# A change to a kernel

A Trainium2 kernel in Tile for eight cores. Each change is traced through the code before it is run; then its result is given, and at the end why.

## The inputs

From the reference program:

~~~python
D_MODEL = 2048
BATCH = 1
SEQ = 256
DEPTH = 2
N_MIXERS = 4
DEEPNORM_ALPHA = (2.0 * DEPTH) ** 0.25
DEEPNORM_BETA = (8.0 * DEPTH) ** -0.25
LN_EPS = 1e-5
D_FF = 4 * D_MODEL
NEG_INF = -1e30
LRU_WIDTH = D_MODEL
LRU_BLOCKS = 8
LRU_BLOCK_W = LRU_WIDTH // LRU_BLOCKS
CONV_WIDTH = 4
LRU_C = 8.0
ATTN_HEAD_DIM = 128
ATTN_HEADS = D_MODEL // ATTN_HEAD_DIM
MOBA_BLOCK = 256
MOBA_TOPK = 3
MOBA_Q_CHUNK = 16
ROPE_THETA = 500000.0
ROPE_DIM = ATTN_HEAD_DIM // 4
RWKV_HEAD_DIM = 64
RWKV_HEADS = D_MODEL // RWKV_HEAD_DIM
RWKV_DECAY_LORA = 96
RWKV_AAA_LORA = 96
RWKV_GATE_LORA = 256
RWKV_LNX_EPS = 64e-5
POOL_WINDOWS = (2, 4, 8, 16)
POOL_GROUPS = len(POOL_WINDOWS)
POOL_GROUP_W = D_MODEL // POOL_GROUPS
kernel_name = "hybrid_rglru_moba_rwkv7_pool_deepnorm"
~~~

The reference program's inputs, by name, type and shape, before any split over the cores:

~~~text
x: bfloat16 [1, 256, 2048]
ln_g: bfloat16 [2, 2, 2048]
ln_b: bfloat16 [2, 2, 2048]
mlp_w1: bfloat16 [2, 2048, 8192]
mlp_w2: bfloat16 [2, 8192, 2048]
rg_w_in: bfloat16 [1, 2048, 4096]
rg_conv_w: bfloat16 [1, 4, 2048]
rg_conv_b: bfloat16 [1, 2048]
rg_gate_a_w: bfloat16 [1, 8, 256, 256]
rg_gate_a_b: bfloat16 [1, 8, 256]
rg_gate_x_w: bfloat16 [1, 8, 256, 256]
rg_gate_x_b: bfloat16 [1, 8, 256]
rg_lambda: bfloat16 [1, 2048]
rg_w_out: bfloat16 [1, 2048, 2048]
moba_w_qkv: bfloat16 [1, 2048, 6144]
moba_w_out: bfloat16 [1, 2048, 2048]
rwkv_mu: bfloat16 [0, 6, 2048]
rwkv_w_rkv: bfloat16 [0, 3, 2048, 2048]
rwkv_w0: bfloat16 [0, 2048]
rwkv_w_w1: bfloat16 [0, 2048, 96]
rwkv_w_w2: bfloat16 [0, 96, 2048]
rwkv_a0: bfloat16 [0, 2048]
rwkv_a_w1: bfloat16 [0, 2048, 96]
rwkv_a_w2: bfloat16 [0, 96, 2048]
rwkv_g_w1: bfloat16 [0, 2048, 256]
rwkv_g_w2: bfloat16 [0, 256, 2048]
rwkv_k_k: bfloat16 [0, 2048]
rwkv_k_a: bfloat16 [0, 2048]
rwkv_r_k: bfloat16 [0, 32, 64]
rwkv_lnx_g: bfloat16 [0, 2048]
rwkv_lnx_b: bfloat16 [0, 2048]
rwkv_w_out: bfloat16 [0, 2048, 2048]
pool_w: bfloat16 [0, 4, 512, 512]
pool_scale: bfloat16 [0, 2048]
~~~

## The kernel

This version passes the check below.

~~~python
import numpy as np
import ml_dtypes
from contextlib import ExitStack
from concourse import mybir, bass
F32 = mybir.dt.float32
BF = mybir.dt.bfloat16
AF = mybir.ActivationFunctionType
OP = mybir.AluOpType
AX = mybir.AxisListType
M8 = ("core_a", "core_b", "hbm")
D = 2048
ALPHA = 4.0 ** 0.25
EPS = 1e-5
GR = [list(range(8))]
T = 256
NX = 30
def input_shard_spec():
    return {
        "x": (None, None, M8),
        "mlp_w1": (None, None, M8),
        "mlp_w2": (None, M8, None),
        "rg_conv_w": (None, None, M8),
        "rg_conv_b": (None, M8),
        "rg_gate_a_w": (None, M8, None, None),
        "rg_gate_a_b": (None, M8, None),
        "rg_gate_x_w": (None, M8, None, None),
        "rg_gate_x_b": (None, M8, None),
        "rg_lambda": (None, M8),
        "rg_w_out": (None, None, M8),
        "moba_w_out": (None, None, M8),
        "ln_g": (None, None, M8),
        "ln_b": (None, None, M8),
    }
def _consts():
    bf = np.zeros((128, 128 + 128 + 32), np.float32)
    bf[:, :128] = np.eye(128)
    i = np.arange(128)
    bf[:, 128:256] = np.where(i[None, :] <= i[:, None], 0.0, -1e30)
    for m in range(32):
        bf[(m + 16) % 32, 256 + m] = 1.0
    pos = np.arange(T, dtype=np.float32)
    inv = (np.float32(500000.0) ** (-np.arange(0, 32, 2, dtype=np.float32) / np.float32(32))).astype(np.float32)
    ang = (pos[:, None] * inv[None, :]).astype(np.float32)
    c, s = np.cos(ang).T, np.sin(ang).T
    f = np.zeros((32, 512), np.float32)
    f[:16, :T] = c
    f[16:, :T] = c
    f[:16, T:] = -s
    f[16:, T:] = s
    return bf.astype(ml_dtypes.bfloat16), f
def kernel(tc, ins, outs):
    nc = tc.nc
    ET = mybir.EngineType
    with tc.manual_schedule(engines={ET.PE, ET.Activation, ET.DVE, ET.Pool, ET.SP}):
        _body(tc, nc, ins, outs)
def _run(gen, hooks):
    for i, _ in enumerate(gen):
        for f in hooks.get(i, ()):
            f()
def _body(tc, nc, ins, outs):
    V, S, G, PE = nc.vector, nc.scalar, nc.gpsimd, nc.tensor
    out = outs[0]
    es = ExitStack()
    cpool = es.enter_context(tc.sbuf_pool(name="cst", bufs=1))
    wpool = es.enter_context(tc.sbuf_pool(name="wts", bufs=8))
    wk = es.enter_context(tc.sbuf_pool(name="wk", bufs=2))
    est = ExitStack()
    erl = est.enter_context(tc.sbuf_pool(name="erl", bufs=1))
    acc = es.enter_context(tc.psum_pool(name="acc", bufs=4))
    tps = es.enter_context(tc.psum_pool(name="tps", bufs=1))
    H = (0, 1)
    def e1(shape, dt, name):
        return erl.tile(shape, dt, name=name)
    def t1(shape, dt, name):
        return cpool.tile(shape, dt, name=name)
    def tpt(shape, dt=BF):
        return tps.tile(shape, dt, name="tp", bufs=2)
    def stt(shape, dt=F32):
        return tps.tile(shape, dt, name="st", bufs=2)
    def acct(shape, dt=F32):
        return acc.tile(shape, dt, name="acc")
    bfc, fc = _consts()
    bfc_d = nc.inline_tensor(bfc, name="bfc")
    fc_d = nc.inline_tensor(fc, name="fc")
    RX = {}
    for l in range(2):
        for h in range(2):
            RX["y", l, h] = t1([128, 8, 2, 128], BF, f"yall{l}{h}")
            RX["yr", l, h] = t1([128, 8, 256], BF, f"yr{l}{h}")
            for s_ in range(2):
                if (l, s_) == (1, 1):
                    RX["st", l, s_, h] = t1([128, 8, 6], F32, f"st8{l}{s_}{h}")
                    RX["fin", h] = t1([128, 8, 256], BF, f"fin{h}")
                    continue
                RX["z", l, s_, h] = t1([128, 8, 2, 130], BF, f"zall{l}{s_}{h}")
                RX["st", l, s_, h] = t1([8, 256], F32, f"st8{l}{s_}{h}")
    cc = es.enter_context(tc.collective(replica_groups=GR, shared_outs=[v[:] for v in RX.values()], sems=NX))
    nx = [0]
    def xch(dst, src, pattern, kind, acq=None):
        sem = cc.sems[nx[0]]
        nx[0] += 1
        inc = cc.remote_dma_broadcast_einops(dst, src, remote_sem=sem, **{kind: pattern})
        cc.wait_inc(sem, inc, acquire=[dst if acq is None else acq])
    DEP = mybir.DependencyInfo(mybir.DependencyClass.Sync, mybir.DependencyReason.DATA)
    hist = []
    KD = 4
    def wload(dst, src, after=None):
        i = nc.sync.dma_start(out=dst, in_=src)
        if after is not None:
            tc.add_manual_dep(i.ins, after.ins.name, DEP, reason="pace")
        if len(hist) >= KD:
            tc.add_manual_dep(i.ins, hist[-KD].ins.name, DEP, reason="pace")
        hist.append(i)
    xo_in = e1([128, 2, 256], BF, "xo_in")
    pid = nc.sync.partition_id()
    prm = e1([128, 128], BF, "prm")
    V.memset(prm[:], 0.0)
    cb = t1([128, 288], BF, "cb")
    nc.scalar.dma_start(out=cb[:], in_=bfc_d[:, :])
    nc.scalar.dma_start(out=xo_in[:], in_=ins["x"][0].rearrange("(h p) c -> p h c", p=128))
    ident = cb[:, 0:128]
    maskneg = cb[:, 128:256]
    rot = cb[:, 256:288]
    row = 0
    ptab = {}
    def flat(name):
        ap = ins[name]
        return ap[tuple([slice(None)] * len(ap.shape))].flatten()
    for name, n in (("rg_conv_w", 8), ("rg_lambda", 2), ("rg_conv_b", 2), ("rg_gate_a_b", 2), ("rg_gate_x_b", 2)):
        (nc.scalar if row < 10 else G).dma_start(out=prm[row:row + n, :], in_=flat(name).rearrange("(r p) -> r p", p=128))
        ptab[name] = row
        row += n
    S.preload_act_table_set("natural_log_exp_and_others")
    win = ins["rg_w_in"][0].rearrange("(k p) c -> p k c", p=128)
    wu = wpool.tile([128, 16, 256], BF, name="w")
    def wu_load(j):
        wload(wu[:, 4 * j:4 * j + 4, :], win[:, 4 * j:4 * j + 4, bass.ds(pid * 256 + 2048, 256)])
    for j in range(4):
        wu_load(j)
    jw = t1([128, 512], BF, "jw")
    V.memset(jw[:], 0.0)
    identf = t1([128, 128], F32, "identf")
    ones = t1([128, 1], BF, "ones")
    V.memset(ones[:], 1.0)
    ones8 = t1([8, 128], F32, "ones8")
    V.memset(ones8[:], 1.0)
    cst = t1([128, 2], F32, "cstc")
    V.memset(cst[:, 0:1], 1e-18)
    V.memset(cst[:, 1:2], float(np.log(0.5)))
    us = e1([128, 2, T + 4], BF, "us")
    V.memset(us[:, :, 0:4], 0.0)
    def warm(n):
        junk = tpt([128, 512], F32)
        for _ in range(n):
            PE.matmul(junk[:], jw[:, 0:128], jw[:], start=True, stop=True)
    xT = [RX["yr", 1, h] for h in H]
    xTo = [e1([128, 256], BF, f"xTo{h}") for h in H]
    xtp = []
    warm(4)
    for h in H:
        tp = tpt([128, 256])
        for kk in range(2):
            PE.transpose(tp[:, kk * 128:(kk + 1) * 128], xo_in[:, h, kk * 128:(kk + 1) * 128], ident)
        V.tensor_copy(xTo[h][:], tp[:])
        xtp.append(tp)
        if h == 0:
            xch(xT[h][:], xTo[h][:], "R p f -> S p R f", "repeat")
    xo = t1([128, 2, T], F32, "xo")
    for h in H:
        V.tensor_scalar(xo[:, :, h * 128:(h + 1) * 128], xtp[h][:].rearrange("p (a t) -> p a t", a=2), ALPHA, None, OP.mult)
    prm2 = e1([16, 128], BF, "prm2")
    G.dma_start(out=prm2[0:8, :], in_=flat("ln_g").rearrange("(r p) -> r p", p=128))
    G.dma_start(out=prm2[8:16, :], in_=flat("ln_b").rearrange("(r p) -> r p", p=128))
    gbs = t1([2, 256], BF, "gbs")
    G.dma_start(out=gbs[0:1, :], in_=ins["ln_g"][1, 1:2, :])
    G.dma_start(out=gbs[1:2, :], in_=ins["ln_b"][1, 1:2, :])
    xch(xT[1][:], xTo[1][:], "R p f -> S p R f", "repeat")
    xtrig = cc.last_trigger
    wga = e1([128, 2, 256], BF, "wga")
    wgx = e1([128, 2, 256], BF, "wgx")
    wload(wga[:], ins["rg_gate_a_w"][0, 0].rearrange("(k p) c -> p k c", p=128), after=xtrig)
    wload(wgx[:], ins["rg_gate_x_w"][0, 0].rearrange("(k p) c -> p k c", p=128))
    wg = wpool.tile([128, 16, 256], BF, name="w")
    for j in range(4):
        wload(wg[:, 4 * j:4 * j + 4, :], win[:, 4 * j:4 * j + 4, bass.ds(pid * 256, 256)])
    def load_wo(ap):
        w = wpool.tile([128, 16, 256], BF, name="w")
        r = ap.rearrange("(k p) c -> p k c", p=128)
        for j in range(4):
            wload(w[:, 4 * j:4 * j + 4, :], r[:, 4 * j:4 * j + 4, :])
        return w
    def w1_pieces(l, w, j, i0, i1, after=None):
        r = ins["mlp_w1"][l].rearrange("(k p) c -> p k c", p=128)
        for i in range(i0, i1):
            wload(w[:, 4 * i:4 * i + 4, :], r[:, 4 * i:4 * i + 4, 256 * j:256 * j + 256], after=after)
            after = None
    def load_w1(l, chunks=range(4), after=None):
        ws = []
        for j in chunks:
            w = wpool.tile([128, 16, 256], BF, name="w")
            w1_pieces(l, w, j, 0, 4, after)
            after = None
            ws.append(w)
        return ws
    def load_w2(l, after=None):
        r = ins["mlp_w2"][l].rearrange("(k p) c -> p k c", p=128)
        ws = []
        for j in range(4):
            w = wpool.tile([128, 8, 512], BF, name="w")
            for i in range(4):
                wload(w[:, 2 * i:2 * i + 2, :], r[:, 2 * i:2 * i + 2, 512 * j:512 * j + 512], after=after)
                after = None
            ws.append(w)
        return ws
    def load_qkv():
        r = ins["moba_w_qkv"][0].rearrange("(k p) c -> p k c", p=128)
        ws = []
        for j in range(3):
            w = wpool.tile([128, 16, 256], BF, name="w")
            for i in range(4):
                wload(w[:, 4 * i:4 * i + 4, :], r[:, 4 * i:4 * i + 4, bass.ds(pid * 256 + 2048 * j, 256)])
            ws.append(w)
        return ws
    wo0 = load_wo(ins["rg_w_out"][0])
    fcs = t1([32, 512], F32, "fcs")
    nc.sync.dma_start(out=fcs[:], in_=fc_d[:, :])
    w1_0 = load_w1(0, range(0, 1))
    w1_0 += [wpool.tile([128, 16, 256], BF, name="w") for _ in range(3)]
    KD = 3
    pp = stt([128, 128], BF)
    pr_ = e1([128, 16], F32, "pr_")
    lt = e1([128, 12], F32, "lt")
    chalf = e1([128, 2], F32, "chalf")
    diag = e1([128, 8, 128], BF, "diag")
    cw = ptab["rg_conv_w"]
    def rg_params():
        PE.transpose(pp[:], prm[:], ident)
        V.tensor_copy(pr_[:], pp[:, 0:16])
        V.tensor_copy(identf[:], ident)
        lam = pr_[:, ptab["rg_lambda"]:ptab["rg_lambda"] + 2]
        V.tensor_scalar(lt[:, 0:2], lam, -1.0, 0.0, OP.mult, OP.max)
        V.tensor_scalar(lt[:, 2:4], lam, -1.0, None, OP.mult)
        V.tensor_tensor(lt[:, 2:4], lt[:, 2:4], lam, OP.min)
        S.activation(lt[:, 4:6], lt[:, 2:4], AF.Exp)
        S.activation(lt[:, 6:8], lt[:, 4:6], AF.Ln, bias=1.0)
        S.preload_act_table_set("exp_and_others")
        for i in range(8):
            V.tensor_scalar(diag[:, i, :], ident, pr_[:, cw + i:cw + i + 1], None, OP.mult)
        V.tensor_tensor(lt[:, 8:10], lt[:, 0:2], lt[:, 6:8], OP.add)
        V.tensor_scalar(chalf[:], lt[:, 8:10], -4.0, None, OP.mult)
    pp2 = stt([128, 16], BF)
    pc = t1([128, 16], F32, "pc")
    pca = t1([128, 16], F32, "pca")
    pay = {}
    grow = t1([128, 2, 256], F32, "grow")
    sel = t1([2, 2, 128], BF, "sel")
    def ln_params():
        PE.transpose(pp2[:], prm2[:], ident[0:16, 0:16])
        V.tensor_copy(pc[:], pp2[:])
        V.tensor_scalar(pca[:], pc[:], ALPHA, None, OP.mult)
        for l, s_ in ((0, 0), (0, 1), (1, 0)):
            o = (l * 2 + s_) * 2
            for h in H:
                p = t1([128, 2, 130], BF, f"pay{l}{s_}{h}")
                G.tensor_copy(p[:, :, 128:129], pc[:, o:o + 2].unsqueeze(2))
                G.tensor_copy(p[:, :, 129:130], pc[:, 8 + o:10 + o].unsqueeze(2))
                pay[l, s_, h] = p
    def last_rows():
        for i in range(2):
            V.tensor_copy(sel[:, i, :], ident[0:2, i:i + 1].broadcast_to((2, 128)))
        P = acct([128, 2, 256])
        for i in range(2):
            PE.matmul(P[:, i, :], sel[:, i, :], gbs[:], start=True, stop=True)
        V.tensor_copy(grow[:], P[:])
    def et(name, dt=F32):
        return [e1([128, 2, 128], dt, f"{name}{h}") for h in H]
    uc, ub, tt = et("uc"), et("ub", BF), [e1([128, 4, 128], F32, f"tt{h}") for h in H]
    a_, th, a2, bx, hh, sq, gl, la = (et(n) for n in ("a_", "th", "a2", "bx", "hh", "sq", "gl", "la"))
    up, gp = [None, None], [None, None]
    def rowsel(r):
        return ident[:, r:r + 1].broadcast_to((128, 128))
    def inproj(dst, w, h):
        P = acct([128, 2, 128])
        dst[h] = P
        for m in range(2):
            for k in range(16):
                PE.matmul(P[:, m, :], w[:, k, m * 128:(m + 1) * 128], xT[h][:, k // 2, (k % 2) * 128:(k % 2 + 1) * 128], start=(k == 0), stop=(k == 15))
                if k % 8 == 7:
                    yield
    def conv(h, e1_=None, e2_=None):
        P = acct([128, 2, 128])
        for m in range(2):
            for j in range(4):
                PE.matmul(P[:, m, :], diag[:, 2 * j + m, :], us[:, m, 1 + j + 128 * h:129 + j + 128 * h], start=(j == 0), stop=False)
            PE.matmul(P[:, m, :], prm[:], rowsel(ptab["rg_conv_b"] + m), start=False, stop=True)
        if h == 0:
            S.copy(ub[h][:], P[:])
        else:
            V.tensor_copy(ub[h][:], P[:])
        V.tensor_copy(uc[h][:], P[:])
    def gates(h):
        P = acct([128, 4, 128])
        for g, w in enumerate((wga, wgx)):
            for m in range(2):
                d = P[:, 2 * g + m, :]
                for k in range(2):
                    PE.matmul(d, w[:, k, m * 128:(m + 1) * 128], ub[h][:, k, :], start=(k == 0), stop=False)
                PE.matmul(d, prm[:], rowsel(ptab["rg_gate_a_b"] + 2 * g + m), start=False, stop=True)
        S.activation(tt[h][:], P[:], AF.Tanh, scale=0.5)
    def decay(h):
        for m in range(2):
            V.tensor_scalar(la[h][:, m, :], tt[h][:, m, :], chalf[:, m:m + 1], chalf[:, m:m + 1], OP.mult, OP.add)
        S.activation(th[h][:], la[h][:], AF.Tanh, scale=-1.0)
        S.activation(a_[h][:], la[h][:], AF.Exp)
        V.scalar_tensor_tensor(bx[h][:], tt[h][:, 2:4, :], 1.0, uc[h][:], OP.add, OP.mult)
    K2 = 0.7978845608028654
    def gelu_in(h, c):
        gs = e1([128, 2, 128], F32, f"gs{h}")
        V.tensor_copy(gs[:], gp[h][:])
        V.tensor_tensor(sq[h][:], gs[:], gs[:], OP.mult)
        gp[h] = gs
    def gelu_poly(h, c):
        V.tensor_scalar(sq[h][:], sq[h][:], c * 0.044715 * K2, c * K2, OP.mult, OP.add)
        V.tensor_tensor(sq[h][:], sq[h][:], gp[h][:], OP.mult)
    def lru_ln(h):
        S.activation(th[h][:], th[h][:], AF.Ln, bias=cst[:, 0:1])
    def lru_exp(h):
        S.activation(th[h][:], th[h][:], AF.Exp, scale=0.5, bias=cst[:, 1:2])
    def sig(h, i):
        f, kw = ((AF.Exp, {}), (AF.Ln, {"bias": 1.0}), (AF.Exp, {"scale": -1.0}))[i]
        S.activation(sq[h][:], sq[h][:], f, **kw)
    def scans(h):
        for m in range(2):
            init = 0.0 if h == 0 else hh[0][:, m, 127:128]
            V.tensor_tensor_scan(hh[h][:, m, :], a_[h][:, m, :], bx[h][:, m, :], init, OP.mult, OP.add)
    def lru_bx(h):
        V.tensor_tensor(bx[h][:], bx[h][:], th[h][:], OP.mult)
    def lru_gl(h):
        if h == 0:
            V.scalar_tensor_tensor(gl[h][:], hh[h][:], 0.5, gp[h][:], OP.mult, OP.mult)
        else:
            V.tensor_tensor(gl[h][:], hh[h][:], gp[h][:], OP.mult)
    def lru_a2(h):
        V.tensor_tensor(a2[h][:], a_[h][:], a_[h][:], OP.mult)
    def lru_om(h):
        V.scalar_tensor_tensor(th[h][:], a2[h][:], 1.0, th[h][:], OP.add, OP.mult)
    yb = [wk.tile([128, 2, 128], BF, name="yb") for _ in H]
    def y_send(h):
        if h == 0:
            i = V.scalar_tensor_tensor(yb[h][:], sq[h][:], 1.0, gl[h][:], OP.add, OP.mult)
        else:
            i = V.tensor_tensor(yb[h][:], gl[h][:], sq[h][:], OP.mult)
        xch(RX["y", 0, h][:], yb[h][:], "R p k t -> S p R k t", "repeat")
        return i
    def to_exp():
        S.preload_act_table_set("natural_log_exp_and_others")
    warm(8)
    rg_params()
    _run(inproj(up, wu, 0), {})
    S.copy(us[:, :, 4:132], up[0][:])
    _run(inproj(up, wu, 1), {0: [lambda: conv(0)], 1: [lambda: gates(0)]})
    S.copy(us[:, :, 132:260], up[1][:])
    decay(0)
    to_exp()
    lru_a2(0)
    lru_om(0)
    ln_params()
    warm(1)
    conv(1)
    lru_ln(0)
    lru_exp(0)
    S.preload_act_table_set("exp_and_others")
    _run(inproj(gp, wg, 0), {0: [lambda: gates(1)]})
    lru_bx(0)
    scans(0)
    gelu_in(0, 1.0)
    decay(1)
    gelu_poly(0, 1.0)
    lru_gl(0)
    S.activation(sq[0][:], sq[0][:], AF.Tanh)
    _run(inproj(gp, wg, 1), {})
    lru_a2(1)
    y0 = y_send(0)
    w1_pieces(0, w1_0[1], 1, 0, 3, after=y0)
    to_exp()
    lru_om(1)
    gelu_in(1, -2.0)
    gelu_poly(1, -2.0)
    V.tensor_scalar(sq[1][:], sq[1][:], 80.0, None, OP.min)
    lru_ln(1)
    lru_exp(1)
    for i in range(3):
        sig(1, i)
    lru_bx(1)
    scans(1)
    lru_gl(1)
    y1 = y_send(1)
    w1_pieces(0, w1_0[1], 1, 3, 4, after=y1)
    warm(11)
    est.close()
    lt_ = es.enter_context(tc.sbuf_pool(name="late", bufs=2, reuse_waits="tile"))
    def lng(l, s, kk):
        c = (l * 2 + s) * 2 + kk
        return pc[:, c:c + 1]
    zt = {}
    late_copy = {}
    sent = {}
    stb = {}
    xab = {}
    def send_z(P, l, s, h):
        p = pay[l, s, h]
        o = (l * 2 + s) * 2
        i = V.tensor_tensor(p[:, :, 0:128], P, pc[:, o:o + 2].unsqueeze(2).broadcast_to((128, 2, 128)), OP.mult)
        xch(RX["z", l, s, h][:], p[:], "R p k f -> S p R k f", "repeat")
        z = wk.tile([128, 2, 128], F32, name="z", bufs=4)
        zt[l, s, h] = z
        zz = wk.tile([128, 2, 2, 128], BF, name="zz")
        S.copy(zz[:, :, 0, :], P)
        S.activation(zz[:, :, 1, :], P, AF.Square)
        late_copy[l, s, h] = (z, P)
        sent[l, s, h] = i
        return zz
    def send_st(zz, l, s, h):
        sp = stt([1, 256])
        for kk in range(2):
            PE.matmul(sp[:], ones[:], zz[:, kk].rearrange("p a t -> p (a t)"), start=(kk == 0), stop=(kk == 1))
        sr = wk.tile([1, 256], F32, name="sr")
        S.copy(sr[:], sp[:])
        xch(RX["st", l, s, h][:], sr[:], "R p f -> S (R p) f", "repeat")
        z, P = late_copy[l, s, h]
        S.copy(z[:], P)
    def stats(l, s, h):
        tp_ = stt([128, 2, 128])
        PE.matmul(tp_[:].rearrange("p a t -> p (a t)"), ones8[:], RX["st", l, s, h][:], start=True, stop=True)
        nm = wk.tile([128, 128], F32, name="nm")
        rs = wk.tile([128, 128], F32, name="rs")
        m2 = wk.tile([128, 128], F32, name="m2")
        V.tensor_scalar(nm[:], tp_[:, 0, :], -1.0 / D, None, OP.mult)
        V.tensor_tensor(m2[:], nm[:], nm[:], OP.mult)
        V.scalar_tensor_tensor(rs[:], tp_[:, 1, :], 1.0 / D, m2[:], OP.mult, OP.subtract)
        V.tensor_scalar(rs[:], rs[:], 0.0, EPS, OP.max, OP.add)
        S.activation(rs[:], rs[:], AF.Ln)
        S.activation(rs[:], rs[:], AF.Exp, scale=-0.5)
        stb[l, s, h] = (nm, rs)
    def own_norm(l, s, h):
        z = zt[l, s, h]
        nm, rs = stb[l, s, h]
        xa = wk.tile([128, 2, 128], F32, name="xa", bufs=3)
        G.tensor_tensor(z[:], z[:], nm[:].unsqueeze(1).broadcast_to((128, 2, 128)), OP.add)
        G.tensor_tensor(z[:], z[:], rs[:].unsqueeze(1).broadcast_to((128, 2, 128)), OP.mult)
        o = (l * 2 + s) * 2
        for kk in range(2):
            c = o + kk
            G.tensor_scalar(xa[:, kk, :], z[:, kk, :], pca[:, c:c + 1], pca[:, 8 + c:9 + c], OP.mult, OP.add)
        xab[l, s, h] = xa
    def fold(P, nm, rs):
        gb = wk.tile([128, 2], F32, name="gb", bufs=4)
        S.copy(gb[:], P[:, 128:130])
        t = wk.tile([128, 128], F32, name="ft", bufs=3)
        V.scalar_tensor_tensor(t[:], nm[:], gb[:, 0:1], P[:, 0:128], OP.mult, OP.add)
        V.tensor_tensor(t[:], t[:], rs[:], OP.mult)
        return t, gb[:, 1:2]
    hTs, yrs = {}, {}
    def mlp1(ws, l, order):
        for h in H:
            hTs[l, h] = lt_.tile([128, 8, 128], BF, name="hT")
        pf, pa = [], []
        def drain(keep):
            while pf and (l, 0, pf[0][1]) in stb:
                P, h, m = pf.pop(0)
                t, b = fold(P, *stb[l, 0, h])
                pa.append((t, b, h, m))
            while len(pa) > keep:
                t, b, h, m = pa.pop(0)
                r = wk.tile([128, 128], F32, name="fr", bufs=3)
                S.activation(r[:], t[:], AF.Relu, bias=b)
                S.activation(hTs[l, h][:, m, :], r[:], AF.Square)
        for h, m in order:
            za = RX["z", l, 0, h]
            P = acct([128, 130])
            for k in range(16):
                PE.matmul(P[:], ws[m // 2][:, k, (m % 2) * 128:(m % 2 + 1) * 128], za[:, k // 2, k % 2, :], start=(k == 0), stop=(k == 15))
            pf.append((P, h, m))
            yield
            drain(1)
        drain(0)
    def mlp2(ws, l, h):
        hT = hTs[l, h]
        yp = lt_.tile([128, 16, 128], BF, name="yp")
        for g in range(4):
            P = acct([128, 4, 128])
            for i in range(4):
                m = 4 * g + i
                for k in range(8):
                    PE.matmul(P[:, i, :], ws[g][:, k, i * 128:(i + 1) * 128], hT[:, k, :], start=(k == 0), stop=(k == 7))
            if g % 2 == 0:
                V.tensor_copy(yp[:, 4 * g:4 * g + 4, :], P[:])
            else:
                S.copy(yp[:, 4 * g:4 * g + 4, :], P[:])
            if g == 3:
                xch(RX["yr", l, h][:], yp[:].rearrange("p (s m) t -> p s (m t)", s=8), "R p S f -> S p R f", "rearrange")
            yield
    zzb = {}
    def sum_send(l, h):
        yr = RX["yr", l, h]
        xa = xab[l, 0, h]
        P = acct([128, 2, 128])
        Pf = P[:].rearrange("p a t -> p (a t)")
        for kk in range(2):
            PE.matmul(P[:, kk, :], identf[:], xa[:, kk, :], start=(kk == 0), stop=False)
        for r in range(8):
            PE.matmul(Pf, ident, yr[:, r, :], start=False, stop=(r == 7))
        zzb[l, 1, h] = send_z(P[:], l, 1, h)
    def proj_send(wo, l, h, mid=None):
        yall = RX["y", l, h]
        res = xo[:, :, h * 128:(h + 1) * 128] if l == 0 else xab[0, 1, h][:]
        P = acct([128, 2, 128])
        for m in range(2):
            PE.matmul(P[:, m, :], identf[:], res[:, m, :], start=True, stop=False)
            for k in range(16):
                PE.matmul(P[:, m, :], wo[:, k, m * 128:(m + 1) * 128], yall[:, k // 2, k % 2, :], start=False, stop=(k == 15))
            if m == 0 and mid:
                mid()
        zzb[l, 0, h] = send_z(P[:], l, 0, h)
    def st_send(l, s, h):
        send_st(zzb[l, s, h], l, s, h)
    A = [(0, m) for m in range(8)]
    B = [(1, m) for m in range(8)]
    proj_send(wo0, 0, 0)
    for j in (2, 3):
        w1_pieces(0, w1_0[j], j, 0, 4, after=sent[0, 0, 0])
    warm(2)
    st_send(0, 0, 0)
    warm(5)
    proj_send(wo0, 0, 1)
    w2_0 = load_w2(0)
    wqkv = load_qkv()
    wo1 = load_wo(ins["moba_w_out"][0])
    _run(mlp1(w1_0, 0, A[0:4] + B[0:2] + A[4:8] + B[2:8]), {
        0: [lambda: st_send(0, 0, 1)],
        1: [lambda: stats(0, 0, 0)],
        3: [last_rows],
        5: [lambda: stats(0, 0, 1)],
        6: [lambda: own_norm(0, 0, 0)],
        9: [lambda: own_norm(0, 0, 1)]})
    _run(mlp2(w2_0, 0, 0), {})
    _run(mlp2(w2_0, 0, 1), {1: [lambda: sum_send(0, 0)], 2: [lambda: st_send(0, 1, 0)]})
    qk = lt_.tile([128, 4, T], BF, name="qk", bufs=1)
    vT = lt_.tile([128, 2, T], BF, name="vT", bufs=1)
    vv = lt_.tile([128, 2, 2, 128], BF, name="vv", bufs=1)
    SC = 128 ** -0.5
    qp, qt = {}, {}
    def qmm(h, j):
        P = acct([128, 130])
        w = wqkv[j // 2]
        m = j % 2
        za = RX["z", 0, 1, h]
        for k in range(16):
            PE.matmul(P[:], w[:, k, m * 128:(m + 1) * 128], za[:, k // 2, k % 2, :], start=(k == 0), stop=(k == 15))
        qp[h, j] = P
    def qfold(h, j):
        qt[h, j] = fold(qp[h, j], *stb[0, 1, h])
    def qact(h, j):
        sl = slice(h * 128, (h + 1) * 128)
        t, b = qt[h, j]
        return S.activation(qk[:, j, sl] if j < 4 else vT[:, j - 4, sl], t[:], AF.Identity, bias=b)
    def rope(h):
        sl = slice(h * 128, (h + 1) * 128)
        rp_ = stt([32, 4, 128])
        for j in range(4):
            PE.matmul(rp_[:, j, :], rot, qk[:, j, sl], start=True, stop=True)
        r1 = lt_.tile([32, 4, 128], F32, name="r1", bufs=1)
        r2 = lt_.tile([32, 4, 128], F32, name="r2", bufs=1)
        cosb = fcs[:, h * 128:(h + 1) * 128].unsqueeze(1).broadcast_to((32, 4, 128))
        sinb = fcs[:, T + h * 128:T + (h + 1) * 128].unsqueeze(1).broadcast_to((32, 4, 128))
        G.tensor_tensor(r1[:], qk[0:32, :, sl], cosb, OP.mult)
        V.tensor_tensor(r2[:], rp_[:], sinb, OP.mult)
        V.tensor_tensor(qk[0:32, :, sl], r1[:], r2[:], OP.add)
    def vtok(h):
        sl = slice(h * 128, (h + 1) * 128)
        tp = tpt([128, 2, 128])
        for i in range(2):
            PE.transpose(tp[:, i, :], vT[:, i, sl], ident)
        S.copy(vv[:, h], tp[:])
    pbs, spb = {}, {}
    def scores(h):
        sl = slice(h * 128, (h + 1) * 128)
        nk = (h + 1) * 128
        Sp = acct([128, 2, 256])
        for hd in range(2):
            for kb in range(h + 1):
                dst = Sp[:, hd, kb * 128:(kb + 1) * 128]
                last = kb == h
                PE.matmul(dst, qk[:, hd, sl], qk[:, 2 + hd, kb * 128:(kb + 1) * 128], start=True, stop=not last)
                if last:
                    PE.matmul(dst, ident, maskneg, start=False, stop=True)
        spb[h] = Sp
    def softmax(h):
        Sp = spb[h]
        nk = (h + 1) * 128
        mx = lt_.tile([128, 2], F32, name="mx")
        V.tensor_reduce(mx[:], Sp[:, :, 0:nk], AX.X, OP.max)
        V.tensor_scalar(mx[:], mx[:], -SC, None, OP.mult)
        pr = lt_.tile([128, 2, 256], BF, name="pr", bufs=1)
        sm = lt_.tile([128, 2], F32, name="sm")
        for hd in range(2):
            S.activation(pr[:, hd, 0:nk], Sp[:, hd, 0:nk], AF.Exp, bias=mx[:, hd:hd + 1], scale=SC, accum_out=sm[:, hd:hd + 1])
        V.reciprocal(sm[:], sm[:])
        pb = lt_.tile([128, 2, 256], BF, name="pb", bufs=1)
        for hd in range(2):
            V.tensor_scalar(pb[:, hd, 0:nk], pr[:, hd, 0:nk], sm[:, hd:hd + 1], None, OP.mult)
        pbs[h] = pb
    pTs = {}
    def ptr(h):
        pb = pbs[h]
        pT = lt_.tile([128, 2, 2, 128], BF, name="pT")
        tp = tpt([128, 2, 2, 128])
        for hd in range(2):
            for kb in range(h + 1):
                PE.transpose(tp[:, hd, kb, :], pb[:, hd, kb * 128:(kb + 1) * 128], ident)
        V.tensor_copy(pT[:, :, 0:h + 1, :], tp[:, :, 0:h + 1, :])
        pTs[h] = pT
    def pv(h):
        pT = pTs[h]
        O = acct([128, 2, 128])
        for hd in range(2):
            for kb in range(h + 1):
                PE.matmul(O[:, hd, :], vv[:, kb, hd, :], pT[:, hd, kb, :], start=(kb == 0), stop=(kb == h))
        ob = wk.tile([128, 2, 128], BF, name="yb")
        i = S.copy(ob[:], O[:])
        xch(RX["y", 1, h][:], ob[:], "R p k t -> S p R k t", "repeat")
        return i
    qmm(0, 0)
    stats(0, 1, 0)
    qmm(0, 1)
    qfold(0, 0)
    qmm(0, 2)
    qact(0, 0)
    qfold(0, 1)
    qact(0, 1)
    sum_send(0, 1)
    qmm(0, 3)
    qfold(0, 2)
    qact(0, 2)
    qmm(0, 4)
    qfold(0, 3)
    qact(0, 3)
    st_send(0, 1, 1)
    w1_1 = load_w1(1, range(0, 3))
    rope(0)
    qfold(0, 4)
    qact(0, 4)
    qmm(0, 5)
    own_norm(0, 1, 0)
    scores(0)
    stats(0, 1, 1)
    qfold(0, 5)
    qact(0, 5)
    softmax(0)
    qmm(1, 0)
    vtok(0)
    qmm(1, 1)
    qfold(1, 0)
    ptr(0)
    qact(1, 0)
    qmm(1, 2)
    qfold(1, 1)
    ob0 = pv(0)
    w1_1 += load_w1(1, range(3, 4), after=ob0)
    qact(1, 1)
    qfold(1, 2)
    qact(1, 2)
    qmm(1, 3)
    qfold(1, 3)
    qact(1, 3)
    qmm(1, 4)
    rope(1)
    qfold(1, 4)
    qact(1, 4)
    qmm(1, 5)
    own_norm(0, 1, 1)
    proj_send(wo1, 1, 0, mid=lambda: (scores(1), qfold(1, 5), qact(1, 5)))
    softmax(1)
    vtok(1)
    warm(2)
    ptr(1)
    ob1 = pv(1)
    st_send(1, 0, 0)
    w2_1 = load_w2(1, after=ob1)
    warm(3)
    def outB():
        proj_send(wo1, 1, 1)
    _run(mlp1(w1_1, 1, A[0:5] + B[0:2] + A[5:8] + B[2:8]), {
        0: [lambda: stats(1, 0, 0)],
        1: [outB],
        2: [lambda: st_send(1, 0, 1)],
        5: [lambda: stats(1, 0, 1)],
        6: [lambda: own_norm(1, 0, 0)],
        9: [lambda: own_norm(1, 0, 1)]})
    _run(mlp2(w2_1, 1, 0), {})
    fz = {}
    def last_sum(h):
        yr = RX["yr", 1, h]
        xa = xab[1, 0, h]
        P = acct([128, 256])
        n = 0
        for kk in range(2):
            PE.matmul(P[:, kk * 128:(kk + 1) * 128], xa[:, kk, :], identf[:], start=(kk == 0), stop=False)
        for r in range(8):
            for kk in range(2):
                n += 1
                PE.matmul(P[:, kk * 128:(kk + 1) * 128], yr[:, r, kk * 128:(kk + 1) * 128], ident, start=False, stop=(n == 16))
        bs = wk.tile([128, 6], F32, name="bs")
        V.bn_stats(bs[:], P[:])
        xch(RX["st", 1, 1, h][:], bs[:], "R p f -> S p R f", "repeat")
        zg = wk.tile([128, 256], F32, name="zg")
        V.tensor_tensor(zg[:], P[:], grow[:, 0, :], OP.mult)
        fz[h] = zg
    def last_norm(h):
        zg = fz[h]
        c = wk.tile([128, 4], F32, name="fc")
        V.bn_aggr(c[:, 0:2], RX["st", 1, 1, h][:].rearrange("p r f -> p (r f)"))
        V.tensor_scalar(c[:, 1:2], c[:, 1:2], 0.0, EPS, OP.max, OP.add)
        S.activation(c[:, 2:3], c[:, 1:2], AF.Ln)
        S.activation(c[:, 2:3], c[:, 2:3], AF.Exp, scale=-0.5)
        V.scalar_tensor_tensor(c[:, 3:4], c[:, 0:1], -1.0, c[:, 2:3], OP.mult, OP.mult)
        t = wk.tile([128, 256], F32, name="lt1")
        V.scalar_tensor_tensor(t[:], grow[:, 0, :], c[:, 3:4], grow[:, 1, :], OP.mult, OP.add)
        o = wk.tile([128, 256], BF, name="lo")
        V.scalar_tensor_tensor(o[:], zg[:], c[:, 2:3], t[:], OP.mult, OP.add)
        xch(RX["fin", h][:], o[:], "R p f -> S p R f", "repeat")
    def last_store(h):
        nc.sync.dma_start(out=out[0, h * 128:(h + 1) * 128, :], in_=RX["fin", h][:].rearrange("p r f -> p (r f)"))
    _run(mlp2(w2_1, 1, 1), {1: [lambda: last_sum(0)], 2: [lambda: last_norm(0)]})
    last_store(0)
    warm(5)
    last_sum(1)
    last_norm(1)
    last_store(1)
    es.close()
~~~

## The check

Each version is built for the chip and then run in the instruction-level simulator with its race detector on. The run must end, and the outputs must be finite and agree with the reference within bounds. A version can fail by a data race, a semaphore race, a deadlock, NaN or inf, wrong values, a read of memory that it has not written, or a refusal by the build. The simulator fills memory that was never written with NaN and refuses most reads of bytes that still belong to an earlier tile. Tile gives a tile its slot at its first write; tiles of one tag take their slots in the order in which the code first writes them, while other ready work may be reordered; a deadlock over slots is found when the kernel is built. The race detector takes semaphore waits and drains, with what follows from them, as order. Queue order serves between TensorE's matmuls and transposes, except in the row-tile case below; on another engine it does not order a compute instruction's write after an earlier compute instruction's read, whatever the distance. It also counts as data races, when nothing orders them, two engines on one PSUM bank and 32-partition quadrant, reads included; two matmuls from different row tiles of one tiling mode into one bank and quadrant; and two Pool instructions in which different Q7 cores both read or both write the same 16 partitions, the cores being counted from each operand's start partition. A wait on an engine's compute instruction covers its earlier compute instructions. Most reads of SBUF or PSUM bytes last written under another tensor's name are refused, padding included.

## Change 1, to the kernel above

~~~diff
--- before.py
+++ after.py
@@ -143,20 +143,20 @@
     ones = t1([128, 1], BF, "ones")
     V.memset(ones[:], 1.0)
     ones8 = t1([8, 128], F32, "ones8")
-    V.memset(ones8[:], 1.0)
+    V.memset(ones8[:], 1.0 / D)
     cst = t1([128, 2], F32, "cstc")
     V.memset(cst[:, 0:1], 1e-18)
     V.memset(cst[:, 1:2], float(np.log(0.5)))
     us = e1([128, 2, T + 4], BF, "us")
     V.memset(us[:, :, 0:4], 0.0)
-    def warm(n):
-        junk = tpt([128, 512], F32)
+    def warm(n, pool=tpt):
+        junk = pool([128, 512], F32)
         for _ in range(n):
             PE.matmul(junk[:], jw[:, 0:128], jw[:], start=True, stop=True)
     xT = [RX["yr", 1, h] for h in H]
     xTo = [e1([128, 256], BF, f"xTo{h}") for h in H]
     xtp = []
-    warm(4)
+    warm(4, acct)
     for h in H:
         tp = tpt([128, 256])
         for kk in range(2):
@@ -354,7 +354,7 @@
         return i
     def to_exp():
         S.preload_act_table_set("natural_log_exp_and_others")
-    warm(8)
+    warm(7, acct)
     rg_params()
     _run(inproj(up, wu, 0), {})
     S.copy(us[:, :, 4:132], up[0][:])
@@ -395,6 +395,7 @@
     scans(1)
     lru_gl(1)
     y1 = y_send(1)
+    last_rows()
     w1_pieces(0, w1_0[1], 1, 3, 4, after=y1)
     warm(11)
     est.close()
@@ -435,9 +436,9 @@
         nm = wk.tile([128, 128], F32, name="nm")
         rs = wk.tile([128, 128], F32, name="rs")
         m2 = wk.tile([128, 128], F32, name="m2")
-        V.tensor_scalar(nm[:], tp_[:, 0, :], -1.0 / D, None, OP.mult)
+        V.tensor_scalar(nm[:], tp_[:, 0, :], -1.0, None, OP.mult)
         V.tensor_tensor(m2[:], nm[:], nm[:], OP.mult)
-        V.scalar_tensor_tensor(rs[:], tp_[:, 1, :], 1.0 / D, m2[:], OP.mult, OP.subtract)
+        V.tensor_tensor(rs[:], tp_[:, 1, :], m2[:], OP.subtract)
         V.tensor_scalar(rs[:], rs[:], 0.0, EPS, OP.max, OP.add)
         S.activation(rs[:], rs[:], AF.Ln)
         S.activation(rs[:], rs[:], AF.Exp, scale=-0.5)
@@ -453,13 +454,18 @@
             c = o + kk
             G.tensor_scalar(xa[:, kk, :], z[:, kk, :], pca[:, c:c + 1], pca[:, 8 + c:9 + c], OP.mult, OP.add)
         xab[l, s, h] = xa
-    def fold(P, nm, rs):
-        gb = wk.tile([128, 2], F32, name="gb", bufs=4)
-        S.copy(gb[:], P[:, 128:130])
+    gbt = {}
+    def fold(P, key, nm, rs):
+        if key not in gbt:
+            gbt[key] = t1([128, 2], F32, "gb%d%d" % key)
+            S.copy(gbt[key][:], P[:, 128:130])
+        gb = gbt[key]
         t = wk.tile([128, 128], F32, name="ft", bufs=3)
         V.scalar_tensor_tensor(t[:], nm[:], gb[:, 0:1], P[:, 0:128], OP.mult, OP.add)
         V.tensor_tensor(t[:], t[:], rs[:], OP.mult)
         return t, gb[:, 1:2]
+    def zcols(h):
+        return 130 if h == 0 else 128
     hTs, yrs = {}, {}
     def mlp1(ws, l, order):
         for h in H:
@@ -468,7 +474,7 @@
         def drain(keep):
             while pf and (l, 0, pf[0][1]) in stb:
                 P, h, m = pf.pop(0)
-                t, b = fold(P, *stb[l, 0, h])
+                t, b = fold(P, (l, m), *stb[l, 0, h])
                 pa.append((t, b, h, m))
             while len(pa) > keep:
                 t, b, h, m = pa.pop(0)
@@ -479,7 +485,7 @@
             za = RX["z", l, 0, h]
             P = acct([128, 130])
             for k in range(16):
-                PE.matmul(P[:], ws[m // 2][:, k, (m % 2) * 128:(m % 2 + 1) * 128], za[:, k // 2, k % 2, :], start=(k == 0), stop=(k == 15))
+                PE.matmul(P[:, 0:zcols(h)], ws[m // 2][:, k, (m % 2) * 128:(m % 2 + 1) * 128], za[:, k // 2, k % 2, 0:zcols(h)], start=(k == 0), stop=(k == 15))
             pf.append((P, h, m))
             yield
             drain(1)
@@ -539,7 +545,6 @@
     _run(mlp1(w1_0, 0, A[0:4] + B[0:2] + A[4:8] + B[2:8]), {
         0: [lambda: st_send(0, 0, 1)],
         1: [lambda: stats(0, 0, 0)],
-        3: [last_rows],
         5: [lambda: stats(0, 0, 1)],
         6: [lambda: own_norm(0, 0, 0)],
         9: [lambda: own_norm(0, 0, 1)]})
@@ -556,15 +561,16 @@
         m = j % 2
         za = RX["z", 0, 1, h]
         for k in range(16):
-            PE.matmul(P[:], w[:, k, m * 128:(m + 1) * 128], za[:, k // 2, k % 2, :], start=(k == 0), stop=(k == 15))
+            PE.matmul(P[:, 0:zcols(h)], w[:, k, m * 128:(m + 1) * 128], za[:, k // 2, k % 2, 0:zcols(h)], start=(k == 0), stop=(k == 15))
         qp[h, j] = P
     def qfold(h, j):
-        qt[h, j] = fold(qp[h, j], *stb[0, 1, h])
+        qt[h, j] = fold(qp[h, j], (2, j), *stb[0, 1, h])
     def qact(h, j):
         sl = slice(h * 128, (h + 1) * 128)
         t, b = qt[h, j]
         return S.activation(qk[:, j, sl] if j < 4 else vT[:, j - 4, sl], t[:], AF.Identity, bias=b)
-    def rope(h):
+    rps = {}
+    def rope_mm(h):
         sl = slice(h * 128, (h + 1) * 128)
         rp_ = stt([32, 4, 128])
         for j in range(4):
@@ -575,6 +581,10 @@
         sinb = fcs[:, T + h * 128:T + (h + 1) * 128].unsqueeze(1).broadcast_to((32, 4, 128))
         G.tensor_tensor(r1[:], qk[0:32, :, sl], cosb, OP.mult)
         V.tensor_tensor(r2[:], rp_[:], sinb, OP.mult)
+        rps[h] = (r1, r2)
+    def rope_add(h):
+        r1, r2 = rps[h]
+        sl = slice(h * 128, (h + 1) * 128)
         V.tensor_tensor(qk[0:32, :, sl], r1[:], r2[:], OP.add)
     def vtok(h):
         sl = slice(h * 128, (h + 1) * 128)
@@ -595,16 +605,25 @@
                 if last:
                     PE.matmul(dst, ident, maskneg, start=False, stop=True)
         spb[h] = Sp
-    def softmax(h):
+    def smax(h):
         Sp = spb[h]
         nk = (h + 1) * 128
         mx = lt_.tile([128, 2], F32, name="mx")
         V.tensor_reduce(mx[:], Sp[:, :, 0:nk], AX.X, OP.max)
         V.tensor_scalar(mx[:], mx[:], -SC, None, OP.mult)
+        return mx
+    smb = {}
+    def exps(h, mx):
+        Sp = spb[h]
+        nk = (h + 1) * 128
         pr = lt_.tile([128, 2, 256], BF, name="pr", bufs=1)
         sm = lt_.tile([128, 2], F32, name="sm")
         for hd in range(2):
             S.activation(pr[:, hd, 0:nk], Sp[:, hd, 0:nk], AF.Exp, bias=mx[:, hd:hd + 1], scale=SC, accum_out=sm[:, hd:hd + 1])
+        smb[h] = (pr, sm)
+    def snorm(h):
+        pr, sm = smb[h]
+        nk = (h + 1) * 128
         V.reciprocal(sm[:], sm[:])
         pb = lt_.tile([128, 2, 256], BF, name="pb", bufs=1)
         for hd in range(2):
@@ -634,37 +653,40 @@
     stats(0, 1, 0)
     qmm(0, 1)
     qfold(0, 0)
+    qfold(0, 1)
     qmm(0, 2)
     qact(0, 0)
-    qfold(0, 1)
+    qfold(0, 2)
     qact(0, 1)
+    qact(0, 2)
     sum_send(0, 1)
     qmm(0, 3)
-    qfold(0, 2)
-    qact(0, 2)
-    qmm(0, 4)
     qfold(0, 3)
     qact(0, 3)
+    qmm(0, 4)
     st_send(0, 1, 1)
     w1_1 = load_w1(1, range(0, 3))
-    rope(0)
+    rope_mm(0)
     qfold(0, 4)
     qact(0, 4)
+    rope_add(0)
     qmm(0, 5)
     own_norm(0, 1, 0)
     scores(0)
+    qfold(0, 5)
+    mx = smax(0)
+    qact(0, 5)
+    exps(0, mx)
     stats(0, 1, 1)
-    qfold(0, 5)
-    qact(0, 5)
-    softmax(0)
+    snorm(0)
     qmm(1, 0)
     vtok(0)
+    qfold(1, 0)
     qmm(1, 1)
-    qfold(1, 0)
     ptr(0)
     qact(1, 0)
+    qfold(1, 1)
     qmm(1, 2)
-    qfold(1, 1)
     ob0 = pv(0)
     w1_1 += load_w1(1, range(3, 4), after=ob0)
     qact(1, 1)
@@ -674,13 +696,17 @@
     qfold(1, 3)
     qact(1, 3)
     qmm(1, 4)
-    rope(1)
+    rope_mm(1)
     qfold(1, 4)
     qact(1, 4)
+    rope_add(1)
     qmm(1, 5)
     own_norm(0, 1, 1)
-    proj_send(wo1, 1, 0, mid=lambda: (scores(1), qfold(1, 5), qact(1, 5)))
-    softmax(1)
+    qfold(1, 5)
+    qact(1, 5)
+    mxs = []
+    proj_send(wo1, 1, 0, mid=lambda: (scores(1), mxs.append(smax(1)), exps(1, mxs[0])))
+    snorm(1)
     vtok(1)
     warm(2)
     ptr(1)
~~~

### Trace

1. Hunks in order:
 - `ones8` becomes 1/D; `warm` takes a pool argument, and the first two warms use tag `acc` (4 PSUM banks) instead of `tp`, the second with 7 matmuls.
 - `last_rows()` moves from hook 3 of `mlp1` to just after `y_send(1)`: one `acc` tile, `sel`, `gbs`, `grow`.
 - `stats` drops its 1/D factors and uses `tensor_tensor` with `tp_[:, 1, :]`.
 - `fold` caches `gb` in `cpool` under a key; `mlp1` and `qmm` use `zcols(h)` columns, 130 or 128.
 - `rope` and `softmax` are split, and the attention calls are reordered.

2. Statistics. `ones8` has one reader, the matmul in `stats`. 1/2048 is a power of two, so the fp32 product yields mean and mean square. `nm` is then minus the mean, `m2` its square, and `rs` is mean square minus `m2`. The subtract has one PSUM input and one SBUF input; the Trainium skill's PSUM page forbids only two PSUM tensor inputs on VectorE. The values match the old ones.

3. Warm. `acct([128, 512], F32)` is 2048 bytes, one bank. `jw` is zeroed before the first call, and nothing reads the junk. Does the extra use starve `acc`? The first six tiles are warm, warm, up0, up1, conv0, gates0. The fifth and sixth writes need two banks back, and both warm tiles have only PE accesses already ahead on the queue. conv1 can then take the bank of up0, whose `S.copy` into `us` was issued earlier. gp0 needs one more bank back, and up1 is likewise copied. No release depends on a later PE instruction.

4. `last_rows` early. Who writes its inputs? `gbs` rows 0 and 1 come from two DMAs near the top; `sel` is written inside from `ident`, which is a slice of `cb`. `sel` and `grow` are `cpool` tiles, so `est.close()` does not touch them. At the call gp1 has been copied to `gs` by `gelu_in(1, -2.0)` and the gates tile consumed by Tanh, so a bank is available. The second `start=True` clears bits of the bank but not data, and neither group accumulates further. `grow` is first read in `last_sum` and `last_norm`. The `xch` sequence gains and loses nothing, so its 30 semaphores keep their order.

5. Cached `gb`. Does any h=1 fold arrive before the h=0 fold with its key? For layer 0 the order is A0-A3, B0, B1, A4-A7, B2-B7, and `pf` is a FIFO: A0 and A1 fold at trip 1, B0 and B1 at trip 5, and B7 is last, after A7. For layer 1 it is A0-A4, B0, B1, A5-A7, B2-B7, with the same property. For attention, `qfold(0, 0)` through `qfold(0, 5)` all precede `qfold(1, 0)`. Keys (0,m), (1,m), (2,j) are 8+8+6 = 22 distinct names.

6. Are the cached values right for h=1? `pay` columns 128 and 129 receive the same `pc` columns for both h, and the weights are the same, so the two product columns agree. With h=1 the matmul writes `P[:, 0:128]`, and `P[:, 128:130]` is read only on a key's first use, always h=0. No unwritten PSUM column is read.

7. Bank order in `fold`. ScalarE's `S.copy(gbt[key][:], P[:, 128:130])` and VectorE's read of `P` share a bank. The VectorE instruction takes `gb[:, 0:1]`, so it waits for the copy; in the h=1 case only VectorE reads `P`. That closes the collision question.

8. Space in bytes: `wts` 65536, the RX tiles 72448, other `cst` 13248, `wk` 23808, `erl` 33472: 208512 with 32-byte padding. The change adds 22 × 32 = 704 and removes 4 × 32 = 128, giving 209088, against about 208 KiB. `late` comes after `erl` closes and needs about 24 KiB. The sum fits.

9. `ft` has 3 slots. In attention, t00, t01 and t02 are live at most; `qfold(0, 3)` reuses t00's slot after `qact(0, 0)` was issued. In `mlp1` trip 5, A3, B0 and B1 are pending: exactly 3, then two are consumed. No wait points forward.

10. Rope. `rope_mm(0)` follows `qact(0, 0)` to `qact(0, 3)`. Between it and `rope_add(0)` only `qact(0, 4)` intervenes, writing `vT`. The add reads `r1` (Pool) and `r2` (which follows the rot matmuls), so both earlier reads of `qk[0:32]` are finished before it writes. `scores(0)` follows `rope_add`. `r1` and `r2`, one slot each, are rewritten in `rope_mm(1)`, after `rope_add(0)`.

11. Softmax. VectorE's `smax` and ScalarE's `exps` share the `Sp` bank; the `bias=mx` operand orders them. `snorm` reads `sm` and `pr` from `exps`. `pr` is reused by `exps(1)` after `snorm(0)`, and `pb` by `snorm(1)` after `ptr(0)`. `stats(0, 1, 1)` between `exps` and `snorm` waits on statistics sent at `st_send(0, 1, 1)`, issued earlier on every core and not needing `snorm`. In the `mid` lambda the tuple evaluates left to right, so `mxs[0]` exists when `exps` is called.

12. `acc` pressure at the tail. `qp[1, 5]` is folded before `proj_send`; during mid, the projection tile and `Sp` are live, and later the projection tile and `O`, as `late_copy` holds the former until `st_send(1, 0, 0)`. At most three of four banks are held. Likewise `sum_send(0, 1)` holds one bank until `st_send(0, 1, 1)`, with only `qmm(0, 3)` and `qmm(0, 4)` between.

13. Weighing: the riskiest new access is the h=1 use of `gbt[key]`, closed by the FIFO `pf.pop(0)` and the h=0-first order. The remaining exposure is slot behaviour and late allocation in `cpool`, where nothing printed fails. The forecast is a pass.

Verdict before the run: it passes the check (chance of passing: 87 in 100).

### Result

The version passed the check.

## Why change 1 passed

A near version was refused by the build:

~~~text
AssertionError: tensor_tensor: in0 and in1 cannot both be in PSUM; an instruction reads at most one non-scalar input from PSUM (copy one to SBUF first)
~~~

From that version to this one:

~~~diff
--- before.py
+++ after.py
@@ -437,6 +437,6 @@
         rs = wk.tile([128, 128], F32, name="rs")
         m2 = wk.tile([128, 128], F32, name="m2")
-        V.tensor_tensor(m2[:], tp_[:, 0, :], tp_[:, 0, :], OP.mult)
         V.tensor_scalar(nm[:], tp_[:, 0, :], -1.0, None, OP.mult)
+        V.tensor_tensor(m2[:], nm[:], nm[:], OP.mult)
         V.tensor_tensor(rs[:], tp_[:, 1, :], m2[:], OP.subtract)
         V.tensor_scalar(rs[:], rs[:], 0.0, EPS, OP.max, OP.add)
~~~

The place nearest to breaking is `stats`. Moving 1/D into `ones8` removes the scaling. The mean and the mean square both lie in `tp_`, a PSUM tile, so a squaring could take that tile twice. The passing line `V.tensor_tensor(m2[:], nm[:], nm[:], OP.mult)` reads only the SBUF copy `nm`, which `V.tensor_scalar(nm[:], tp_[:, 0, :], -1.0, None, OP.mult)` writes first. The next line, `V.tensor_tensor(rs[:], tp_[:, 1, :], m2[:], OP.subtract)`, has one PSUM input and one SBUF input.

The near version differs in one line: `V.tensor_tensor(m2[:], tp_[:, 0, :], tp_[:, 0, :], OP.mult)`, placed before `nm`. Its message, "in0 and in1 cannot both be in PSUM", names that operand pattern.

The rule comes from the message and from the Trainium skill's PSUM page: a VectorE instruction takes at most one tensor input from PSUM. The page adds that the chip reads the second as zeros and reports nothing; here `m2` would then be zero and the variance too large (not run).

The values also hold: 1/2048 is a power of two, so scaling in `ones8` gives the same mean and mean square up to rounding, and the negated mean squares to the same `m2`.

The trace in hindsight. The forecast was right. Step 2 comes nearest to the deciding place: it traces the changed scaling, takes `m2` as the square of `nm`, and counts one PSUM and one SBUF input for the subtract, but it does not count the inputs of the `m2` line, where the near version broke; steps 5 and 6 close the cached `gb`.

Step 10 is false in "only `qact(0, 4)` intervenes": `qfold(0, 4)` also stands between `rope_mm(0)` and `rope_add(0)`. It writes an `ft` tile and a `gbt` entry, not `qk`, so the ordering argument stands. Step 4's "30 semaphores" is the number that `NX` allots; the printed `xch` calls use 26 of them, and their order is unchanged.

The byte total of 209088, the 22 keys and the three pending `ft` tiles at trip 5 recount correctly. The result settles the doubt in step 13 about slots and the late allocations in `cpool`. It does not settle chip behaviour.

To carry over. When a scale factor is moved out of a VectorE step that reads PSUM, count the PSUM tensor inputs of each rewritten instruction, counting the same tile twice if it appears as both inputs.
